# A change to a kernel

A Trainium2 kernel in Tile. Each change is traced through the code before it is run; then its result is given, and at the end why.

## The inputs

From the reference program:

~~~python
D_MODEL = 1024
BATCH = 1
SEQ = 1024
DEPTH = 2
N_MIXERS = 2
N_A = (DEPTH + N_MIXERS - 1) // N_MIXERS
N_B = DEPTH // N_MIXERS
RWKV_HEAD = 64
RWKV_HEADS = D_MODEL // RWKV_HEAD
D_DECAY_LORA = max(32, int(round(1.8 * D_MODEL ** 0.5 / 32)) * 32)
D_AAA_LORA = max(32, int(round(1.8 * D_MODEL ** 0.5 / 32)) * 32)
D_MV_LORA = max(32, int(round(1.3 * D_MODEL ** 0.5 / 32)) * 32)
D_GATE_LORA = max(32, int(round(0.6 * D_MODEL ** 0.8 / 32)) * 32)
GN_EPS = RWKV_HEAD * 1e-5
ATT_HEADS = 16
ATT_HEAD_DIM = D_MODEL // ATT_HEADS
KV_LATENT = 128
IDX_HEADS = 8
IDX_DIM = 64
TOPK_MAX = 256
TOPK_DIV = 4
Q_BLOCK = 128
DSA_PROJ = ATT_HEADS * ATT_HEAD_DIM + KV_LATENT + IDX_HEADS * IDX_DIM + IDX_DIM + IDX_HEADS
REL_BUCKETS = 32
REL_MAX_DIST = 128
FFN_HIDDEN = -(-8 * D_MODEL // (3 * 256)) * 256
DEEPNORM_ALPHA = (2 * DEPTH) ** 0.25
DEEPNORM_BETA = (8 * DEPTH) ** -0.25
LN_EPS = 1e-5
kernel_name = 'hybrid_rwkv7_dsa_deepnorm_adaln'
~~~

The reference program's inputs, by name, type and shape:

~~~text
x: float32 [1, 1024, 1024]
c: float32 [1, 1024]
ada_w: float32 [2, 1024, 6144]
ada_b: float32 [2, 6144]
ln_g: float32 [2, 2, 1024]
ln_b: float32 [2, 2, 1024]
ffn_w_in: float32 [2, 1024, 5632]
ffn_w_out: float32 [2, 2816, 1024]
rwkv_mu: float32 [1, 6, 1024]
rwkv_w_rkv: float32 [1, 3, 1024, 1024]
rwkv_w0: float32 [1, 1024]
rwkv_w1: float32 [1, 1024, 64]
rwkv_w2: float32 [1, 64, 1024]
rwkv_a0: float32 [1, 1024]
rwkv_a1: float32 [1, 1024, 64]
rwkv_a2: float32 [1, 64, 1024]
rwkv_v0: float32 [0, 1024]
rwkv_v1: float32 [0, 1024, 32]
rwkv_v2: float32 [0, 32, 1024]
rwkv_g1: float32 [1, 1024, 160]
rwkv_g2: float32 [1, 160, 1024]
rwkv_k_k: float32 [1, 1024]
rwkv_k_a: float32 [1, 1024]
rwkv_r_k: float32 [1, 16, 64]
rwkv_lnx_g: float32 [1, 1024]
rwkv_lnx_b: float32 [1, 1024]
rwkv_w_out: float32 [1, 1024, 1024]
dsa_w_in: float32 [1, 1024, 1736]
dsa_kv_norm: float32 [1, 128]
dsa_w_uk: float32 [1, 16, 64, 128]
dsa_w_uv: float32 [1, 16, 128, 64]
dsa_w_out: float32 [1, 1024, 1024]
rel_bias: float32 [32, 16]
~~~

## The kernel

This version passes the check below. Parts that the changes do not touch are left out, as marked.

~~~python
import math
from contextlib import ExitStack
import numpy as np
import concourse.bass as bass
import concourse.tile as tile
from concourse import mybir
from concourse._compat import with_exitstack
F32 = mybir.dt.float32
F32R = mybir.dt.float32r
BF16 = mybir.dt.bfloat16
I32 = mybir.dt.int32
I16 = mybir.dt.int16
AF = mybir.ActivationFunctionType
OP = mybir.AluOpType
AX = mybir.AxisListType
PSUM = bass.MemoryType.PSUM
P = 128
T = 1024
D = 1024
KT = D // P
HN = 512
NTT = HN // P
FH = 2816
FT = FH // P
LAG = 3
MH = 3
C0 = 9
RST = 4
GA = (1, 3, 5)
NH = 4
HPS = 4
KAPPA = math.exp(-0.5)
ALPHA = 4.0 ** 0.25
LN_EPS = 1e-5
GN_EPS = 64e-5
RMS_EPS = 1e-6
NEG = -1.0e30
LOWEST = -3.0e38
TOPK = 256
C_ID, C_CEN, C_M, C_M64, C_RST, C_CS, C_CN, C_BLK, C_E4 = 0, 128, 256, 512, 576, 640, 768, 896, 1024
C_ALL = 1025
def constants():
# ... lines 43 to 67 left out
    return a, oh
def dap(ap, off, dims):
    return bass.AP(tensor=ap.tensor, offset=ap.offset + off, ap=[list(d) for d in dims])
@with_exitstack
def trunk(ctx, tc, a, out):
    nc = tc.nc
    S = ctx.enter_context
    def pool(st, name, bufs=1, space=None, side=None):
        kw = {} if space is None else {"space": space}
        if side:
            kw["side"] = side
        return st.enter_context(tc.tile_pool(name=name, bufs=bufs, reuse_waits="tile", **kw))
    cp = pool(ctx, "const")
    wp = pool(ctx, "w")
    cur = []
    def banks(st, name, **bufs):
        cur.append((pool(st, name, space=PSUM), bufs))
        st.callback(cur.pop)
    def psx(tag):
        p, bufs = cur[-1]
        return p.tile([P, 512], F32, tag=tag, bufs=bufs[tag], name="ps" + tag)
# ... lines 89 to 91 left out
    V = nc.vector
    A = nc.scalar
    G = nc.gpsimd
    dma = nc.sync.dma_start
    dma2 = nc.gpsimd.dma_start
    def act(o, i, f=AF.Identity, **kw):
        return A.activation(o, i, f, **kw)
    lastv, lastg = [None], [None]
    def sub(eng, lo, x, hi):
        i = eng.tensor_tensor(lo, x, hi.bitcast(F32), op=OP.subtract)
        (lastv if eng is V else lastg)[0] = i
    def hilo(hi, lo, x, eng=G):
        V.tensor_scalar(hi, x, 1.0, None, op0=OP.mult)
        sub(eng, lo, x, hi)
    def gmul(o, x, y):
        G.tensor_tensor(o, x, y, op=OP.mult)
    cst = cp.tile([P, C_ALL], F32, name="cst")
# ... lines 109 to 111 left out
    vf = cp.tile([P, NV1 + NV2 + 48], F32, name="vf")
    modf = cp.tile([P, 2, 48], F32, name="modf")
    sa = ExitStack()
    banks(sa, "psA", t=2,u=1,g=3,l=2)
    csr = cp.tile([P, 8, 32], F32, name="csr")
    st0 = wp.tile([P, 1024], F32, tag="wst", bufs=3, name="wst")
# ... lines 118 to 125 left out
    def vec_loads():
        rows = lambda nm, off, k: dap(a[nm], off, [[P, k], [1, P]])
        yield dma(r1[0:48, :], rows("rwkv_mu", 0, 48))
        yield dma(r2[64:112, :], rows("ada_b", 0, 48))
        n = 48
        for nm in ("rwkv_w0", "rwkv_a0", "rwkv_k_k", "rwkv_k_a", "rwkv_r_k"):
            yield dma(r1[n:n + 8, :], rows(nm, 0, 8))
            n += 8
        for nm in ("rwkv_lnx_g", "rwkv_lnx_b"):
            for b in range(2):
                yield dma(r1[n:n + 8, 64 * b:64 * b + 64], dap(a[nm], P * b, [[256, 4], [64, 2], [1, 64]]))
            n += 8
        yield dma(r2[0:32, :], rows("ln_g", 0, 32))
        yield dma(r2[32:64, :], rows("ln_b", 0, 32))
        yield dma(r3[0:48, :], rows("ada_b", 6 * D, 48))
    def vec_turn():
        pt = pst()
        nc.tensor.transpose(pt[:, 0:NV1], r1[:NV1, :], ident[:NV1, :NV1])
        nc.tensor.transpose(pt[:, NV1:NV1 + NV2], r2[:NV2, :], ident[:NV2, :NV2])
        nc.tensor.transpose(pt[:, NV1 + NV2:NV1 + NV2 + 48], r3[:48, :], ident[:48, :48])
        V.tensor_copy(vf, pt[:, 0:264])
        V.tensor_scalar(ommu, mu, -1.0, 1.0, op0=OP.mult, op1=OP.add)
        V.tensor_scalar(omka, kav, -1.0, 1.0, op0=OP.mult, op1=OP.add)
# ... lines 149 to 153 left out
    ommu = cp.tile([P, 48], F32, name="ommu")
    omka = cp.tile([P, 8], F32, name="omka")
    ones = cp.tile([P, 1], F32, name="ones")
    V.memset(ones, 1.0)
    mhalf = cp.tile([P, 8], F32, name="mhalf")
    V.memset(mhalf, -0.5)
    gne = cp.tile([P, 1], F32, name="gne")
# ... lines 161 to 163 left out
    def wst():
        return wp.tile([P, 1024], F32, tag="wst", bufs=3, name="wst")
    def split(st, n=1024, step=512):
        hi, lo = [], []
        for c in range(0, n, step):
            m = min(step, n - c)
            h_ = wp.tile([P, 512], F32R, tag="whi", bufs=6, name="whi")
            l_ = wp.tile([P, 512], F32R, tag="wlo", bufs=6, name="wlo")
            A.copy(h_[:, :m], st[:, c:c + m])
            sub(low[0], l_[:, :m], st[:, c:c + m], h_[:, :m])
            low.append(low.pop(0))
            hi.append(h_)
            lo.append(l_)
        return hi, lo
    def wcols(w, off, ld, ncol=P):
        st = wst()
        dma(st[:, :KT * ncol].rearrange("p (k n) -> p k n", n=ncol), dap(w, off, [[ld, P], [P * ld, KT], [1, ncol]]))
        kp = 512 // ncol
        hi, lo = split(st, KT * ncol, kp * ncol)
        v = lambda t: [t[k // kp][:, k % kp * ncol:k % kp * ncol + ncol] for k in range(KT)]
        return v(hi), v(lo)
    def wrows(w, k0, nk, col, ld, perm=False):
        st = wst()
        st3 = st[:, :nk * 512].rearrange("p (k n) -> p k n", n=512)
        if perm:
            for b in range(2):
                dma(st3[64 * b:64 * b + 64], dap(w, (k0 + b) * P * ld + col, [[ld, 64], [64 * ld, 2], [1, 512]]))
        else:
            dma(st3, dap(w, k0 * P * ld + col, [[ld, P], [P * ld, nk], [1, 512]]))
        hi, lo = split(st, nk * 512)
        return hi, lo
    def mm3(o, lh, ll, rh, rl, first, last):
        mm(o, lh, rh, start=first, stop=False)
        mm(o, lh, rl, start=False, stop=False)
        mm(o, ll, rh, start=False, stop=last)
    bank = ["g"]
    def proj_fm(w, off, ld, xhi, xlo, ncol=P, c=slice(0, 512)):
        wh, wl = wcols(w, off, ld, ncol)
        o = psx(bank[0])
        for k in range(KT):
            mm3(o[:ncol, c], wh[k], wl[k], xhi[k][:, c], xlo[k][:, c], k == 0, k == KT - 1)
        return o
    modd = [tc.dram_tile([48, P], F32, name=f"modd{l}") for l in range(2)]
    def ada_mm(o, st, k0):
        for i, s_ in enumerate(st):
            k = k0 + i
            q = 32 * (k % 4)
            mm(o[q:q + 32, :], csr[:, k, :], s_, start=k < 4, stop=k >= 4, skip_group_check=True)
    def ada_out(l, j, o, tmp):
        pm = tmp()
        A.copy(pm, o)
        mp = pst()
        for i in range(4):
            mm(mp[:, i:i + 1], pm[:, i * P:(i + 1) * P], e4, start=i == 0, stop=True, skip_group_check=True)
        V.tensor_tensor(modf[:, l, j * 4:j * 4 + 4], mp[:, 0:4], adb[l][:, j * 4:j * 4 + 4], op=OP.add)
    def ada(l, j0, j1, stage, tmp):
        for j in range(j0, j1):
            o = psx("l")
            for k2 in range(4):
                st = stage()
                dma(st.rearrange("p (k n) -> p k n", n=512),
                    dap(a["ada_w"], l * D * 6 * D + 2 * k2 * P * 6 * D + j * 512, [[6 * D, P], [P * 6 * D, 2], [1, 512]]))
                ada_mm(o, (st[:, 0:512], st[:, 512:1024]), 2 * k2)
                if k2 < 3:
                    yield
            ada_out(l, j, o, tmp)
            yield
    def take(gen, n=1000):
        for _ in range(n):
            if next(gen, gen) is gen:
                return
    es = [slice(0, 64), slice(64, 128)]
    def weave(ga, na, gb, nb):
        ia = ib = 0
        while ga or gb:
            if ga and (not gb or ia * nb <= ib * na):
                ia += 1
                ga = None if next(ga, ga) is ga else ga
            else:
                ib += 1
                gb = None if next(gb, gb) is gb else gb
    def ada_v(l, j, stage, tmp):
        acc = tmp()
        for k2 in range(4):
            st = stage()
            dma(st.rearrange("p (k n) -> p k n", n=512),
                dap(a["ada_w"], l * D * 6 * D + 2 * k2 * P * 6 * D + j * 512, [[6 * D, P], [P * 6 * D, 2], [1, 512]]))
            for i in range(2):
                k = 2 * k2 + i
                if k == 0:
                    V.tensor_scalar(acc, st[:, 0:512], csr[:, 0, 0:1], None, op0=OP.mult)
                else:
                    V.scalar_tensor_tensor(acc, st[:, i * 512:i * 512 + 512], csr[:, k, 0:1], acc, op0=OP.mult, op1=OP.add)
        mp = pst()
        for i in range(4):
            mm(mp[:, i:i + 1], acc[:, i * P:(i + 1) * P], ones, start=i == 0, stop=True, skip_group_check=True)
        V.tensor_tensor(modf[:, l, j * 4:j * 4 + 4], mp[:, 0:4], adb[l][:, j * 4:j * 4 + 4], op=OP.add)
    def ada_done(l, tmp, c0=0, c1=48):
        pt = pst()
        n = c1 - c0
        nc.tensor.transpose(pt[:n, :P], modf[:, l, c0:c1], ident)
        r = tmp()[:n, :P]
        V.tensor_copy(r, pt[:n, :P])
        dma(modd[l][c0:c1, :], r)
    hsc = cp.tile([P, 4, 8], F32, name="hsc")
    hbi = cp.tile([P, 4, 8], F32, name="hbi")
    def hin_vec(l, s):
        i = 2 * l + s
        sh = modf[:, l, 24 * s:24 * s + 8]
        sc = modf[:, l, 24 * s + 8:24 * s + 16]
        pl, p_s = (i - 1) // 2, (i - 1) % 2
        V.scalar_tensor_tensor(hsc[:, i, :], sc, 1.0, lng(pl, p_s), op0=OP.add, op1=OP.mult)
        V.scalar_tensor_tensor(hbi[:, i, :], sc, 1.0, lnb(pl, p_s), op0=OP.add, op1=OP.mult)
        V.tensor_tensor(hbi[:, i, :], hbi[:, i, :], sh, op=OP.add)
    BW = 384
    bsd = tc.dram_tile([16, P * (BW + 1)], F32, name="bsd")
    def bias_table(tile_):
        st, gr = wst(), tile_()[0:16, 0:BW]
        rb_, oh_ = st[0:32, 0:16], st[0:32, 128:512]
        dma(rb_, a["rel_bias"])
        dma(oh_, a["onehot"])
        o = pst()
        mm(o[:16, 0:BW], rb_, oh_, start=True, stop=True)
        V.tensor_copy(gr, o[:16, 0:BW])
        for q in range(0, P, 16):
            yield dma(bsd.rearrange("h (q i) -> h q i", i=BW + 1)[:, q:q + 16, 0:BW], gr[:, None, :].to_broadcast([16, 16, BW]))
    zd = [[tc.dram_tile([HN, D], F32, name=f"z{i}_{h}") for h in range(2)] for i in range(3)]
    bkd = [tc.dram_tile([P, KT, 2, HN], F32, name=f"bkd{h}") for h in range(2)]
# ... lines 292 to 298 left out
    def g2_order():
        for e in range(2):
            for b in range(2):
                dma(dap(g2d, e * P + b * 64, [[D, 160], [256, 4], [1, 64]]), dap(a["rwkv_g2"], e * 64 + b * P, [[D, 160], [256, 4], [1, 64]]))
    f1 = cp.tile([P, KT, 16], F32, name="f1")
    f2 = cp.tile([P, KT, 16], F32, name="f2")
    hcar = cp.tile([P, KT], F32, name="hcar")
    def ptile(p1, tag="tmp", bufs=7):
        return p1.tile([P, HN], F32, tag=tag, bufs=bufs, name=tag)
    def mixer(hf, p1, h):
        def mix(m, ft, *tag):
            t = ptile(p1, *tag)
            act(t, h[ft][:, 1:513], scale=ommu[:, m * 8 + ft:m * 8 + ft + 1])
            if m == 5 and hf == 0:
                u = ptile(p1, *tag)
                G.tensor_scalar(u, h[ft][:, 0:512], mu[:, m * 8 + ft:m * 8 + ft + 1], None, op0=OP.mult)
                G.tensor_tensor(t, t, u, op=OP.add)
                return t
            V.scalar_tensor_tensor(t, h[ft][:, 0:512], mu[:, m * 8 + ft:m * 8 + ft + 1], t, op0=OP.mult, op1=OP.add)
            return t
        return mix
    def rwkv_head(hf, p1, pr, res, xq=None):
        h = [p1.tile([P, 513], F32, tag="h", bufs=8, name="h") for _ in range(KT)]
# ... lines 322 to 326 left out
        lr = lambda: pr.tile([P, 1024], F32, tag="lr", bufs=2, name="lr")
# ... lines 328 to 332 left out
        gb_ = pr.tile([P, KT, 32], F32, tag="lr2", name="lr2")
        dma(gb_, dap(a["rwkv_g1"], 128, [[160, P], [160 * P, KT], [1, 32]]))
        def turn(tt, q, xt):
            pt = pst()
            for i in range(4):
                nc.tensor.transpose(pt[:, i * P:(i + 1) * P], xt[:, i * P:(i + 1) * P], ident)
            for i in range(4):
                ft = q * 4 + i
                ho, hi_ = h[ft][:, 1 + tt * P:1 + (tt + 1) * P], pt[:, i * P:(i + 1) * P]
                if (tt if hf == 0 else q) % 2 == 0:
                    act(ho, hi_, scale=hsc[:, 0, ft:ft + 1], bias=hbi[:, 0, ft:ft + 1])
                else:
                    V.tensor_scalar(ho, hi_, hsc[:, 0, ft:ft + 1], hbi[:, 0, ft:ft + 1], op0=OP.mult, op1=OP.add)
        if hf == 0:
            yield
        else:
            for tt in range(NTT):
                xt = wst()
                dma(xt, a["x"][0, hf * HN + tt * P:hf * HN + tt * P + P, :])
                for q in range(2):
                    turn(tt, q, xt[:, q * 512:q * 512 + 512])
                yield
        mix = mixer(hf, p1, h)
        pa, pg, pg2 = psx("l"), psx("l"), psx("ut"[hf])
        for ft in range(KT):
            if hf == 0 and ft % 4 == 0:
                for tt in range(NTT):
                    turn(tt, ft // 4, xq[ft // 4][tt])
# ... lines 361 to 368 left out
            if ft % 2 == 1:
                yield
        tw, ta = ptile(pr, "tw", 1), ptile(pr, "ta", 1)
        act(tw[0:64, :], pa[0:64, :], AF.Tanh)
# ... lines 373 to 379 left out
        res += [h, tw, ta]
        yield
    def rwkv_proj(hf, p1, head, between, betweenv):
        tmp = lambda tag="tmp", bufs=7: ptile(p1, tag, bufs)
        h, tw, ta = head
        mix = mixer(hf, p1, h)
        def mix2(m, hook=None):
            hi, lo = [], []
            for ft in range(KT):
                if ft == MH and hook:
                    hook()
                t = mix(m, ft, *(("sp", 4) if m == 1 else ()))
                hi.append(p1.tile([P, HN], F32R, tag="xs", bufs=20, name="xs"))
                lo.append(p1.tile([P, HN], F32R, tag="xs", bufs=20, name="xs"))
                hilo(hi[ft], lo[ft], t, V if ft % 3 == 2 else G)
            return hi, lo
# ... lines 396 to 399 left out
        def low_rank_in():
            res = []
            for t, nm in ((tw, "rwkv_w2"), (ta, "rwkv_a2")):
                xs = [p1.tile([P, HN], F32R, tag="xs", bufs=20, name="xs") for _ in range(2)]
# ... lines 404 to 406 left out
                for c in range(0, D, 512):
                    h_ = wp.tile([P, 512], F32R, tag="whi", bufs=6, name="whi")
# ... lines 409 to 414 left out
        def low_rank_out(lw, la):
            def prod(xs, w, _, ft):
                o = psx("l")
                w_ = w[ft // 4][:, ft % 4 * P:ft % 4 * P + P]
                mm(o, w_, xs[0], start=True, stop=False)
                mm(o, w_, xs[1], start=False, stop=True)
                return o
            for ft in range(KT):
# ... lines 423 to 426 left out
                av.append(p1.tile([P, HN], F32, tag="ak", bufs=16, name="av"))
# ... lines 428 to 431 left out
                d = p1.tile([P, 8, 65], F32, tag="d", bufs=8, name="d")
# ... lines 433 to 435 left out
        def spill(arr, t):
            if arr in "bk":
                for e in range(2):
                    dma(bkd[hf][64 * e:64 * e + 64, spill.ft, "bk".index(arr) ^ e, :], t[64 * e:64 * e + 64, :])
            else:
                dma(vad[hf][:, "var".index(arr), spill.ft, :], t)
# ... lines 442 to 446 left out
        def k_act(fts):
            last = sig[0]
            for ft in fts:
                with tc.issue_after(last.ins):
                    last = act(rn[ft], rn[ft], AF.Ln)
            with tc.issue_after(last.ins):
                for ft in fts:
                    act(rn[ft], rn[ft], AF.Exp, scale=-0.5)
                    em.append(p1.tile([P, 8, 65], F32, tag="em", bufs=2, name="em"))
                    act(em[ft], dd[ft], AF.Exp, scale=KAPPA)
                    sig[0] = act(dd[ft], dd[ft], AF.Exp, scale=-KAPPA)
        def k_rests(fts):
            k_act(fts)
            for ft in fts:
                k_rest(ft, em[ft])
# ... lines 462 to 489 left out
        for ft in range(KT):
            o = proj_fm(a["rwkv_w_rkv"], D * D + ft * P, D, xh, xl)
            kt.append(p1.tile([P, HN], F32, tag="ak", bufs=16, name="kt"))
# ... lines 493 to 530 left out
    def tinv_dve(hf, tp):
        for b in range(2):
            n_ = tp.tile([P, 32, 32], F32, tag="tn", name="tn")
            x_ = tp.tile([P, 32, 32], F32, tag="tx", name="tx")
# ... lines 535 to 538 left out
            for s in range(31):
                m = 31 - s
                t_ = tp.tile([P, 256], F32, tag="tt", bufs=1, name="tt")
# ... lines 542 to 548 left out
            xt = tp.tile([P, 32, 32], F32, tag="tn", name="tn")
# ... lines 550 to 552 left out
    def tinv_merge(hf, g, tp):
        n1, t1, t2 = (tp.tile([P, 8, 32], F32, tag=f"m{i}", name=f"m{i}") for i in range(3))
# ... lines 555 to 560 left out
        for lh in (n1, t1):
            r_ = tp.tile([P, 8, 32], F32, tag="mr", bufs=2, name="mr")
# ... lines 563 to 571 left out
    def load_bkar(hf, c, cbk, car):
        t = slice(c * 64, c * 64 + 64)
        fl = lambda v: v.rearrange("p a f t -> p (a f) t")
        dma(fl(cbk), fl(bkd[hf][:, :, :, t]))
        for e in range(2):
            dma(fl(car[64 * e:64 * e + 64, :, :, e, :]), fl(vad[hf][64 * e:64 * e + 64, 1:3, :, t]))
    with ExitStack() as st:
# ... lines 579 to 585 left out
        def first_chunk():
            sr.close()
            p = pool(sc0, "chunk0")
            c0.append((p.tile([P, KT, 2, 64], F32, name="ctbk0"), p.tile([P, 2, KT, 2, 64], F32, name="ctar0")))
            cbk, car = c0[0]
            G.memset(car[64:128, :, :, 0, :], 0.0)
            G.memset(car[0:64, :, :, 1, :], 0.0)
            load_bkar(0, 0, cbk, car)
# ... lines 594 to 597 left out
        def betweenv(i):
            take(ti[1], 4)
            if i % 2:
                tinv_merge(0, i // 2, tpA)
        def between0(i):
            if i < 8:
                take(ad, 2)
            if 8 <= i < 16:
                take(hg[1], 1)
# ... lines 607 to 624 left out
        def first(src):
            n1[0] += 1
            t = ptile(p1, "ak", 16) if n1[0] <= 16 else p1.tile([P, HN], F32R, tag="xs", bufs=20, name="xs").bitcast(F32)
            dma(t, src)
            take(vl, 1)
            return t
        def ada_tiles(j):
            return [first(dap(a["ada_w"], k * P * 6 * D + j * 512, [[6 * D, P], [1, 512]])) for k in range(KT)]
        def x_tiles(q):
            xq[q] += [first(a["x"][0, tt * P:tt * P + P, q * 512:q * 512 + 512]) for tt in range(NTT)]
        def ada_first(js, ws):
            for j, w in zip(js, ws):
                o = psx("g")
                ada_mm(o, w, 0)
                ada_out(0, j, o, tmp_)
            c = slice(js[0] * 4, js[0] * 4 + 4)
            V.tensor_scalar(hsc[:, 0, c], modf[:, 0, js[1] * 4:js[1] * 4 + 4], 1.0, None, op0=OP.add)
            V.tensor_copy(hbi[:, 0, c], modf[:, 0, js[0] * 4:js[0] * 4 + 4])
# ... lines 643 to 662 left out
    def ln_tiles(l, s, big):
        g = gbp.tile([P, D], F32, tag="G", name="G")
        dma(g, dap(modd[l], (24 * s + 16) * P, [[0, P], [1, D]]))
        if 2 * l + s == 0:
            return g, None, None
        i = 2 * l + s - 1
        lg, lb = big(), big()
        dma(lg, dap(a["ln_g"], i * D, [[0, P], [1, D]]))
        dma(lb, dap(a["ln_b"], i * D, [[0, P], [1, D]]))
        V.tensor_scalar(lg, lg, ALPHA, None, op0=OP.mult)
        V.tensor_scalar(lb, lb, ALPHA, None, op0=OP.mult)
        return g, lg, lb
    def resid(l, s, hf, tt, lnt, r=None):
        held = r is not None
        if not held:
            r = p2.tile([P, D], F32, tag="R", bufs=2, name="R") if l + s == 0 else rtile()
# ... lines 679 to 688 left out
    def evac_y(r, o, n, lnt, tp):
        t = tp()
        V.scalar_tensor_tensor(t, lnt[0][:, n * 512:n * 512 + 512], 1.0, o, op0=OP.add, op1=OP.mult)
        V.tensor_tensor(r[:, n * 512:n * 512 + 512], r[:, n * 512:n * 512 + 512], t, op=OP.add)
    def layernorm(l, s, hf, tt, r, tp, eng=V):
        st6 = tp.tile([P, 2, 6], F32, tag="st6", bufs=2, name="st6")
        for n in range(2):
            V.bn_stats(st6[:, n, :], r[:, n * 512:n * 512 + 512])
        mv = tp.tile([P, 4], F32, tag="mv", bufs=2, name="mv")
# ... lines 698 to 712 left out
    NK = [(n, k2) for n in range(2) for k2 in range(KT // 2)]
    def out_pair(w, l, s, hf, q, xh, xl, c, lnt, rr, tp, bk, perm=False, order=NK):
        c = [slice(c + i * P, c + i * P + P) for i in range(2)]
        o = {}
        for n, k2 in order:
# ... lines 718 to 725 left out
            if k2 == KT // 2 - 1:
                for i in range(2):
                    evac_y(rr[2 * q + i], o[n][i], n, lnt, lambda: tp.tile([P, 512], F32, tag="yt", bufs=2, name="yt"))
# ... lines 729 to 731 left out
    def hint():
        return hp.tile([P, HN], F32R, tag="hin", bufs=16, name="hin")
    def hf32():
        return hp.tile([P, HN], F32, tag="hf32", bufs=2, name="hf32")
    def big():
        return bp[0].tile([P, D], F32, tag="z4", bufs=8, name="z4")
    bp = []
    def rtile():
        return rz.tile([P, D], F32, tag="R", bufs=4, name="R")
    def hin_prep(i, hf, zt=None, hook=None):
# ... lines 742 to 747 left out
        for ft in range(KT):
# ... lines 749 to 753 left out
            t = hp.tile([P, HN], F32, tag="hf32", bufs=2, name="hf32")
# ... lines 755 to 760 left out
    def hin_pair(i, q, zt, hi, lo):
        for f0 in range(0, KT, 2):
            pt = pst()
            for f in range(2):
                for j in range(2):
                    nc.tensor.transpose(pt[:, (2 * f + j) * P:(2 * f + j + 1) * P], zt[2 * q + j][:, (f0 + f) * P:(f0 + f + 1) * P], ident)
            for f in range(2):
                ft, c, o = f0 + f, slice(q * 256, q * 256 + 256), pt[:, f * 256:f * 256 + 256]
                t = hp.tile([P, HN], F32, tag="hf32", bufs=2, name="hf32")[:, 0:256]
                act(hi[ft][:, c], o, scale=hsc[:, i, ft:ft + 1], bias=hbi[:, i, ft:ft + 1])
                V.tensor_scalar(t, o, hsc[:, i, ft:ft + 1], hbi[:, i, ft:ft + 1], op0=OP.mult, op1=OP.add)
                (G if f else V).tensor_tensor(lo[ft][:, c], t, hi[ft][:, c].bitcast(F32), op=OP.subtract)
# ... lines 773 to 776 left out
    if True:
        pc = pool(sc, "core")
        yq_tile = lambda: p2.tile([P, KT, 256], F32, tag="yq", bufs=2, name="yq")
        yqs = {0: yq_tile()}
        uv, ttp, ctv = [], [], []
        for i in range(2):
            uv.append(pc.tile([P, 2, KT, 64], F32, name=f"uv{i}"))
            ttp.append(pc.tile([P, KT, 2, 64], F32, name=f"ttp{i}"))
            ctv.append(pc.tile([P, KT, 64], F32, name=f"ctv{i}"))
            if i == 0:
                lz = [pc.tile([P, KT, 2, 64], F32, name="lz0")]
                first_g1 = [pc.tile([P, 2, P], F32, tag="g10", bufs=4, name="g1") for _ in range(4)]
                first_bk = [pc.tile([P, 4, 2, 64], F32, tag="bk0", bufs=2, name="bk") for _ in range(2)]
        s_cur = pc.tile([P, KT, 64], F32, tag="S", bufs=2, name="S")
        lz.append(pc.tile([P, KT, 2, 64], F32, name="lz1"))
        c0.append((pc.tile([P, KT, 2, 64], F32, name="ctbk1"), pc.tile([P, 2, KT, 2, 64], F32, name="ctar1")))
# ... lines 793 to 800 left out
        def load_chunk(hf, c):
            (cbk, cv, car), tt_ = ct[c % 2], ttp[c % 2]
            dma(cv, vad[hf][:, 0, :, c * 64:c * 64 + 64])
            if hf + c:
                load_bkar(hf, c, cbk, car)
            for e in range(2):
                for r, j in ((0, 0), (32, 32)):
                    last = dma(tt_[64 * e + r:64 * e + r + 32, :, e, j:],
                               dap(tsd[hf], (c * 16 + e) * 4096 + r * 64 + j, [[64, 32], [2 * 4096, KT], [1, 64 - j]]))
            return last
        def pre_chunk(hf, c):
# ... lines 812 to 815 left out
            for p in range(0, KT, 2):
# ... lines 817 to 820 left out
                g = first_g1.pop() if first_g1 else pc.tile([P, 2, P], F32, tag=f"g1{c % 2}", bufs=4, name="g1")
# ... lines 822 to 828 left out
            for p in range(0, KT, 4):
# ... lines 830 to 832 left out
                b = first_bk.pop() if first_bk else pc.tile([P, 4, 2, 64], F32, tag=f"bk{c % 2}", bufs=2, name="bk")
# ... lines 834 to 845 left out
        def chain_chunk(hf, c, g1, bk, yq, state):
# ... lines 847 to 854 left out
            zs = pc.tile([P, KT, 64], F32, tag=f"zs{c % 2}", bufs=1, name="zs")
# ... lines 856 to 863 left out
            if gc < 15:
# ... lines 865 to 868 left out
                s_new = pc.tile([P, KT, 64], F32, tag="S", bufs=2, name="S")
                fac = pc.tile([P, KT], F32, tag="fac", bufs=2, name="fac")
# ... lines 871 to 886 left out
        def norm(o, y3, yn=None):
            sq = p2.tile([P, KT, 64], F32, tag="sq", bufs=1, name="sq")
            act(sq.rearrange("p a i -> p (a i)"), o, AF.Square)
            rv = p2.tile([P, KT], F32, tag="rv", bufs=2, name="rv")
# ... lines 891 to 893 left out
            yn = yn or p2.tile([P, KT, 64], F32, tag="yn", bufs=1, name="yn")
# ... lines 895 to 899 left out
        def post_q(hf, q, yq, oh, ol):
            t0 = q * 256
            sg = p2.tile([P, 2, 256], F32, tag="sg", bufs=1, name="sg")
            dma(sg[:, 0, :], sgd[hf][0:128, t0:t0 + 256])
            dma(sg[0:96, 1, :], dap(sgd[hf], 128 * HN + t0, [[0, 3], [HN, 32], [1, 256]]))
            sh, sl = (p2.tile([P, 2, 256], F32R, tag=nm, bufs=1, name=nm) for nm in ("sgh", "sgl"))
# ... lines 906 to 915 left out
            for c in range(0, D, 512):
                h_ = wp.tile([P, 512], F32R, tag="whi", bufs=6, name="whi")
# ... lines 918 to 921 left out
            for ft in range(KT):
                if ft % 2 == 0:
                    bo = p2.tile([P, 2, 256], F32, tag="bo", bufs=3, name="bo")
# ... lines 925 to 929 left out
                r2 = p2.tile([P, 256], F32, tag="r2", bufs=2, name="r2")
                V.scalar_tensor_tensor(r2, yq[:, ft, :], lxg[:, ft:ft + 1], bo[:, ft % 2, :], op0=OP.mult, op1=OP.add)
                V.scalar_tensor_tensor(r2, r2, lxb[:, ft:ft + 1], o, op0=OP.add, op1=OP.mult)
                oh.append(p2.tile([P, 256], F32R, tag="oq", bufs=16, name="oq"))
                ol.append(p2.tile([P, 256], F32R, tag="oq", bufs=16, name="oq"))
                A.copy(oh[ft], r2)
                V.tensor_tensor(ol[ft], r2, oh[ft].bitcast(F32), op=OP.subtract)
                if ft % 2 == 1:
                    yield
        def tail(hf, q, yq):
            oh, ol = [], []
            yield from post_q(hf, q, yq, oh, ol)
            if q == 0:
                lnt[hf] = ln_tiles(0, 0, None)
            rr = {2 * q + i: resid(0, 0, hf, 2 * q + i, lnt[hf]) for i in range(2)}
            yield from out_pair(a["rwkv_w_out"], 0, 0, hf, q, oh, ol, 0, lnt[hf], rr, p2, (otag[0] * 2, otag[0] * 2), True)
        lnt = {}
        state = [s_cur]
        bg = []
        otag = ["o"]
        def back(n=1, keep=0):
            with tc.issue_after(gate[0].ins):
                for _ in range(n):
                    while len(bg) > keep and next(bg[0], bg) is bg:
                        bg.pop(0)
        late = []
# ... lines 956 to 958 left out
        for gc in range(17):
# ... lines 960 to 962 left out
            if gc < 16:
                if c % 4 == 0:
                    yqs[gc // 4] = yqs.get(gc // 4) or yq_tile()
                late.append(chain_chunk(hf, c, *pre, yqs[gc // 4], state))
            if gc == 16:
                (o, y3), = prev
                yr = p2.tile([P, KT, 64], F32, tag="yn", bufs=1, name="yn")
# ... lines 970 to 973 left out
            if gc == 14:
                zt = [rtile() for _ in range(NTT)]
                for tt in range(NTT):
                    dma(zt[tt], zd[0][0][tt * P:tt * P + P, :])
            if gc and c % 4 == 0:
                q = gc // 4 - 1
                bg.append(tail(q // 2, q % 2, yqs[q]))
            if gc < 15:
                pre = pre_chunk((gc + 1) // 8, (gc + 1) % 8)
            if gc < 14:
                ld = load_chunk((gc + 2) // 8, (gc + 2) % 8)
                if gc == 1:
                    gate[0] = ld
            if 1 <= gc < 5:
                tinv_merge(1, gc - 1, pc)
# ... lines 989 to 996 left out
    def rest(gate):
        for _ in range(RST):
            if bg and next(bg[0], bg) is bg:
                bg.pop()
                s2.close()
                bp.append(pool(ctx, "big", side="right"))
    FG = ((0, 8), (8, 15), (15, 22))
    NPAIR = 5
    bt = []
    def ffn(l, hfs, zt, step=lambda gate: None, x=None, pairs=False):
        with ExitStack() as st:
            tp = pool(st, f"ffn{l}{hfs[0]}")
            yt = lambda: tp.tile([P, 512], F32, tag="yt", bufs=2, name="yt")
            win, wo = a["ffn_w_in"], a["ffn_w_out"]
            bi, bo_ = l * D * 2 * FH, l * FH * D
            def gate_up(j, c, h_, l_):
                og = proj_fm(win, bi + j * P, 2 * FH, *x, c=c)
                sl = tp.tile([P, HN], F32, tag="sl", bufs=2, name="sl")
                act(sl[:, c], og[:, c], AF.Silu)
                ou = proj_fm(win, bi + FH + j * P, 2 * FH, *x, c=c)
                V.tensor_tensor(sl[:, c], sl[:, c], ou[:, c], op=OP.mult)
                hilo(h_[:, c], l_[:, c], sl[:, c], V)
            for hf in hfs:
                for g, (j0, j1) in enumerate(FG):
                    hh, hl = [], []
                    hid = lambda: tp.tile([P, HN], F32R, tag="hid", bufs=16, name="hid")
                    if g == 0 and pairs:
                        for q in range(2):
                            if q:
                                hin_pair(2 * l + 1, q, zt, *x)
                            for j in range(NPAIR):
# ... lines 1028 to 1031 left out
                                step(hl[j])
                    after = lastg[0]
                    for j in range(j0 + len(hh), j1):
                        hh.append(hid())
                        hl.append(hid())
                        gate_up(j, slice(0, HN), hh[-1], hl[-1])
                        step(hl[-1])
                        if l == 0 and hf == 0 and j in (4, 6):
                            ada_v(0, 8 + j // 2, big, yt)
                            if j == 6:
                                ada_done(0, yt, 40, 48)
                        if l == 0 and hf == 0 and j >= 8 and j % 2 == 0:
                            ada_v(1, j // 2 - 4, big, yt)
                        if l == 0 and hf == 1 and j < 10 and j % 2 == 0:
                            ada_v(1, 7 + j // 2, big, yt)
                        if l == 0 and hf == 1 and j == 10:
                            ada_done(1, yt)
                            hin_vec(1, 0)
                            hin_vec(1, 1)
                            bt.append(bias_table(hf32))
                        if l == 0 and hf == 1 and j >= 10:
                            take(bt[0], 1)
                    if g == 0:
                        lnt = ln_tiles(l, 1, big)
                        with tc.issue_after(after.ins) if pairs else ExitStack():
                            rr = [resid(l, 1, hf, tt, lnt, zt[tt] if hf == hfs[0] else None) for tt in range(NTT)]
                    if g == 2 and hf != hfs[-1]:
                        x = hin_prep(2 * l + 1, hf + 1)
                    for tt2, n in ([(None, 0), (None, 1)] if g < 2 or l == 0 else [(0, 0), (0, 1), (1, 0), (1, 1)]):
                        tts = range(NTT) if tt2 is None else range(2 * tt2, 2 * tt2 + 2)
                        o = quad() if tt2 is None else [psg(), psx("gx"[n])]
                        for k2 in range(0, j1 - j0, 2):
                            nk = min(2, j1 - j0 - k2)
                            wh, wl = wrows(wo, j0 + k2, nk, bo_ + n * 512, D)
                            step(wl[0])
                            for i_, tt in enumerate(tts):
                                for i in range(nk):
                                    k = k2 + i
                                    mm3(o[i_], hh[k][:, tt * P:tt * P + P], hl[k][:, tt * P:tt * P + P],
                                        wh[i], wl[i], k == 0, k == j1 - j0 - 1)
                        for i_, tt in enumerate(tts):
                            evac_y(rr[tt], o[i_], n, lnt, yt)
                        if tt2 is not None and n == 1:
                            if l == 1 and tt2 == 0:
                                fin.clear()
                                for nm in ("ln_g", "ln_b"):
                                    fin.append(big())
                                    dma(fin[-1], dap(a[nm], 3 * D, [[0, P], [1, D]]))
                            for tt in tts:
                                if l == 1 and hf == 0 and tt2 == 1:
                                    pend.append((l, 1, hf, tt, rr[tt]))
                                else:
# ... lines 1084 to 1088 left out
    LDW = 1736
# ... lines 1090 to 1093 left out
    with kw:
        ak = pool(kw, "attkeep")
        ckvh = ak.tile([P, 8, P], F32R, name="ckvh")
        ckvl = ak.tile([P, 8, P], F32R, name="ckvl")
        ckh = ak.tile([P, T], F32R, name="ckh")
        ckl = ak.tile([P, T], F32R, name="ckl")
        msk = {}
        for b in range(2, 8):
            msk[b] = ak.tile([P, (b + 1) * P], F32, name=f"sc{b}")
        msk[0] = cst[:, C_CN:C_CN + P]
        msk[1] = ak.tile([P, 256], F32, name="mk1")
        V.memset(msk[1][:, 0:128], 0.0)
        V.tensor_copy(msk[1][:, 128:256], cst[:, C_CN:C_CN + P])
        EV = (9, 3)
        def dsa_proj(hf, tp, kih, kil, kvn, step):
            xh, xl = hin_prep(2, hf)
            dt = lambda: tp.tile([P, HN], F32, tag="dt", bufs=3, name="dt")
# ... lines 1111 to 1117 left out
            wt = tp.tile([P, HN], F32, tag="wt", name="wt")
# ... lines 1119 to 1122 left out
            wix = tp.tile([P, 32], F32, tag="wix", bufs=2, name="wix")
            V.tensor_copy(wix, pt[:, 0:32])
            qi = []
            for i in range(4):
                o = proj_fm(win, 1152 + i * P, LDW, xh, xl)
                h_ = tp.tile([P, HN], F32R, tag="qi", bufs=8, name="qi")
                l_ = tp.tile([P, HN], F32R, tag="qi", bufs=8, name="qi")
# ... lines 1130 to 1132 left out
            def latent():
# ... lines 1134 to 1139 left out
                st_ = tp.tile([P, 12], F32, tag="rms", bufs=2, name="rms")
                jk = tp.tile([P, P], F32, tag="jk", bufs=2, name="jk")
# ... lines 1142 to 1157 left out
            def query(ft):
                o = proj_fm(win, ft * P, LDW, xh, xl)
                t = dt()
                A.copy(t, o)
                dma(qd[hf][ft], t)
                step(t)
# ... lines 1164 to 1166 left out
            for b in range(hf * 4, hf * 4 + 4):
# ... lines 1168 to 1172 left out
                for h in range(8):
                    if h % EV[hf] == EV[hf] - 1 and left:
                        query(left.pop(0))
                    r0 = 64 * (h % 2)
                    qh, ql = (q[r0:r0 + 64, tl] for q in qi[h // 2])
                    wcol = wix[:, (b - hf * 4) * 8 + h:(b - hf * 4) * 8 + h + 1]
                    for s0, s1 in zip(cut, cut[1:]):
                        o = psg()
                        mm3(o[:, :s1 - s0], qh, ql, kih[r0:r0 + 64, s0:s1], kil[r0:r0 + 64, s0:s1], True, True)
                        rl = tp.tile([P, 512], F32, tag="rl", bufs=3, name="rl")
# ... lines 1183 to 1195 left out
        def topk(hf):
            bl = [b for b in range(hf * 4, hf * 4 + 4) if b >= 2]
            n = len(bl)
            key, fl, cd, gi = (ak.tile([P, n], I32, tag=f"{nm}{hf}", name=nm) for nm in ("key", "fl", "cd", "gi"))
            ct_ = ak.tile([P, n], F32, tag=f"ct{hf}", name="ct_")
            cf, kf, gf = cd.bitcast(F32), fl.bitcast(F32), gi.bitcast(F32)
            jb = big().bitcast(BF16)
            yield
            k16 = []
            room = 0
            for b in bl:
                w = (b + 1) * P
                if room < w:
                    t, room = big().bitcast(I16), 2 * T
                k = t[:, 2 * T - room:2 * T - room + w]
                room -= w
                x = msk[b].bitcast(I32)
                i_ = big().bitcast(I32)[:, :w]
                V.tensor_scalar(i_, x, 31, 0x7fffffff, op0=OP.arith_shift_right, op1=OP.bitwise_and)
                V.tensor_tensor(i_, i_, x, op=OP.bitwise_xor)
                V.tensor_copy(k, i_.bitcast(I16)[:, 1::2])
                k16.append(k)
            def count(src):
                for i, b in enumerate(bl):
                    w = (b + 1) * P
                    V.tensor_scalar(jb[:, :w], src[i], cf[:, i:i + 1], 0.0, op0=OP.is_ge, op1=OP.add, accum_out=ct_[:, i:i + 1])
            th2 = ak.tile([P, n], F32, tag=f"th2{hf}", name="th2")
            nb = ak.tile([P, n], F32, tag=f"nb{hf}", name="nb")
            ja = big().bitcast(BF16)
            for i, b in enumerate(bl):
                V.memset(th2[:, i:i + 1], 2.0 * TOPK - (b + 1) * P - 0.5)
            V.memset(kf, 2.0 ** 15)
            V.memset(nb, 0.5)
            for bit in range(15, -1, -1):
# ... lines 1230 to 1233 left out
                if bit:
                    V.tensor_scalar(nb, kf, 0.5 - 2.0 ** (bit - 1), None, op0=OP.add)
                yield
            V.tensor_scalar(kf, kf, -1.0, None, op0=OP.mult)
            V.tensor_copy(key, kf)
# ... lines 1239 to 1242 left out
            for bit in range(15, -1, -1):
# ... lines 1244 to 1247 left out
                V.tensor_tensor(fl, fl, gi, op=OP.bitwise_xor)
                yield
            for i, b in enumerate(bl):
                w = (b + 1) * P
                th = kf[:, i:i + 1]
                V.tensor_scalar(jb[:, :w], msk[b], th, 0.0, op0=OP.is_gt, op1=OP.add, accum_out=ct_[:, i:i + 1])
                V.tensor_scalar(ct_[:, i:i + 1], ct_[:, i:i + 1], -1.0, float(TOPK), op0=OP.mult, op1=OP.add)
                eq = big()
                V.tensor_scalar(eq[:, :w], msk[b], th, None, op0=OP.is_equal)
                V.tensor_tensor_scan(eq[:, :w], eq[:, :w], eq[:, :w], 0.0, op0=OP.add, op1=OP.max)
# ... lines 1258 to 1260 left out
                V.tensor_scalar(msk[b], msk[b], -1.0, -NEG, op0=OP.add, op1=OP.mult)
            yield
        def hook(gen, per=1, first=True):
            if first:
                next(gen)
            def step(gate):
                with tc.issue_after(lastv[0].ins):
                    take(gen, per)
            return step
        def attention(hf):
            with ExitStack() as st:
# ... lines 1272 to 1274 left out
                def load_q(p):
                    q = hf32()
                    dma(q, qd[hf][p])
                    qh = tp.tile([P, HN], F32R, tag="qh", bufs=2, name="qh") if p else hint()
                    ql = tp.tile([P, HN], F32R, tag="ql", bufs=2, name="ql") if p else hint()
                    hilo(qh, ql, q)
                    return qh, ql
                def recip(p, sm):
                    V.reciprocal(sm[:, 8:16], sm[:, 0:8])
                    pt = psx("tu"[hf])
                    nc.tensor.transpose(pt[:8, :P], sm[:, 8:16], ident)
                    rc = tp.tile([P, 256], F32, tag="mb", bufs=3, name="rc")[0:8, :P]
                    V.tensor_copy(rc, pt[:8, :P])
                    dma(rcd[hf][p], rc)
                    rb = tp.tile([P, 4, P], F32, tag="rb", name="rb")
                    for e in range(2):
                        dma(rb[64 * e:64 * e + 64], dap(rcd[hf], p * 8 * P + e * P, [[0, 64], [2 * P, 4], [1, P]]))
                    return rb
                def finish(p, rb, oT):
                    rbf = rb.rearrange("p a b -> p (a b)")
                    V.tensor_tensor(rbf, rbf, oT, op=OP.mult)
                    oh.append(hint())
                    ol.append(hint())
                    hilo(oh[p], ol[p], rbf, V if p >= KT - 2 else G)
                q_, end, cps = load_q(0), None, {}
                for p in range(KT):
                    qh, ql = q_
                    uk = tp.tile([P, P], F32, tag="uk", bufs=1, name="uk") if p else wst()[:, 0:P]
                    dma(uk, dap(a["dsa_w_uk"], p * P * P, [[P, P], [1, P]]))
                    if p:
                        ukh = tp.tile([P, P], F32R, tag="ukh", bufs=1, name="ukh")
                        ukl = tp.tile([P, P], F32R, tag="ukl", bufs=1, name="ukl")
# ... lines 1307 to 1310 left out
                    uvw = tp.tile([P, 2, 64], F32, tag="uvw", bufs=1, name="uvw")
                    dma(uvw, dap(a["dsa_w_uv"], 2 * p * P * 64, [[64, P], [P * 64, 2], [1, 64]]))
                    bias = tp.tile([P, 2, 256], F32, tag="bias", bufs=2, name="bias") if p else hf32().rearrange("p (a n) -> p a n", a=2)
                    dma(bias, dap(bsd, 2 * p * P * (BW + 1) + 127, [[BW, P], [P * (BW + 1), 2], [1, 256]]))
                    sm = tp.tile([P, 16], F32, tag="sm", bufs=2, name="sm")
                    ols = []
                    for e in range(2):
# ... lines 1318 to 1327 left out
                        lh = tp.tile([P, HN], F32R, tag="lh", bufs=2, name="lh")
                        ll = tp.tile([P, HN], F32R, tag="ll", bufs=2, name="ll")
# ... lines 1330 to 1332 left out
                        for bi in range(4):
# ... lines 1334 to 1337 left out
                            mb = tp.tile([P, 256], F32, tag="mb", bufs=3, name="mb")
                            G.tensor_tensor(mb[:, 256 - w:], msk[b][:, n - w:n], bias[:, e, 256 - w:], op=OP.add)
                            lg = big()
                            mx = tp.tile([P, 4], F32, tag="mx", bufs=8, name="mx")
# ... lines 1342 to 1359 left out
                        for s in range(nb[3]):
# ... lines 1361 to 1367 left out
                            ph = tp.tile([P, 512], F32R, tag="ph", bufs=5, name="ph")
                            pl = tp.tile([P, 512], F32R, tag="ph", bufs=5, name="pl")
# ... lines 1370 to 1379 left out
                        ols.append(tp.tile([P, HN], F32, tag="ols", bufs=2, name="ols"))
# ... lines 1381 to 1402 left out
        with ExitStack() as st:
            tp = pool(st, "dsaproj")
            kvn = tp.tile([P, P], F32, name="kvn")
            dma(kvn, dap(a["dsa_kv_norm"], 0, [[0, P], [1, P]]))
            kih = tp.tile([P, T], F32R, name="kih")
            kil = tp.tile([P, T], F32R, name="kil")
# ... lines 1409 to 1424 left out
_INS = ['x', 'c', 'ada_w', 'ada_b', 'ln_g', 'ln_b', 'ffn_w_in', 'ffn_w_out', 'rwkv_mu', 'rwkv_w_rkv', 'rwkv_w0', 'rwkv_w1',
        'rwkv_w2', 'rwkv_a0', 'rwkv_a1', 'rwkv_a2', 'rwkv_g1', 'rwkv_g2', 'rwkv_k_k', 'rwkv_k_a', 'rwkv_r_k', 'rwkv_lnx_g',
        'rwkv_lnx_b', 'rwkv_w_out', 'dsa_w_in', 'dsa_kv_norm', 'dsa_w_uk', 'dsa_w_uv', 'dsa_w_out', 'rel_bias']
def kernel(**inputs):
# ... lines 1429 to 1437 left out
    for name, v in arrays.items():
        named[f"in_{name}_dram"] = v
        args[name] = nc.dram_tensor(f"in_{name}_dram", v.shape, mybir.dt.from_np(v.dtype), kind="ExternalInput").ap()
    out = nc.dram_tensor("out_0_dram", (1, T, D), F32, kind="ExternalOutput").ap()
# ... lines 1442 to 1446 left out
~~~

## The check

Each version is built for the chip and then run in the instruction-level simulator with its race detector on. The run must end, and the outputs must be finite and agree with the reference within bounds. A version can fail by a data race, a semaphore race, a deadlock, NaN or inf, wrong values, a read of memory that it has not written, or a refusal by the build. The simulator fills memory that was never written with NaN and refuses most reads of bytes that still belong to an earlier tile. Tile gives a tile its slot at its first write; tiles of one tag take their slots in the order in which the code first writes them, while other ready work may be reordered; a deadlock over slots is found when the kernel is built.

## Change 1, to the kernel above

~~~diff
--- before.py
+++ after.py
@@ -96,7 +96,7 @@
     dma2 = nc.gpsimd.dma_start
     def act(o, i, f=AF.Identity, **kw):
         return A.activation(o, i, f, **kw)
-    lastv, lastg = [None], [None]
+    lastv, lastg, lastw = [None], [None], [None]
     def sub(eng, lo, x, hi):
         i = eng.tensor_tensor(lo, x, hi.bitcast(F32), op=OP.subtract)
         (lastv if eng is V else lastg)[0] = i
@@ -177,7 +177,7 @@
         return hi, lo
     def wcols(w, off, ld, ncol=P):
         st = wst()
-        dma(st[:, :KT * ncol].rearrange("p (k n) -> p k n", n=ncol), dap(w, off, [[ld, P], [P * ld, KT], [1, ncol]]))
+        lastw[0] = dma(st[:, :KT * ncol].rearrange("p (k n) -> p k n", n=ncol), dap(w, off, [[ld, P], [P * ld, KT], [1, ncol]]))
         kp = 512 // ncol
         hi, lo = split(st, KT * ncol, kp * ncol)
         v = lambda t: [t[k // kp][:, k % kp * ncol:k % kp * ncol + ncol] for k in range(KT)]
@@ -254,10 +254,13 @@
                     V.tensor_scalar(acc, st[:, 0:512], csr[:, 0, 0:1], None, op0=OP.mult)
                 else:
                     V.scalar_tensor_tensor(acc, st[:, i * 512:i * 512 + 512], csr[:, k, 0:1], acc, op0=OP.mult, op1=OP.add)
+            if k2 < 3:
+                yield
         mp = pst()
         for i in range(4):
             mm(mp[:, i:i + 1], acc[:, i * P:(i + 1) * P], ones, start=i == 0, stop=True, skip_group_check=True)
         V.tensor_tensor(modf[:, l, j * 4:j * 4 + 4], mp[:, 0:4], adb[l][:, j * 4:j * 4 + 4], op=OP.add)
+        yield
     def ada_done(l, tmp, c0=0, c1=48):
         pt = pst()
         n = c1 - c0
@@ -1002,7 +1005,19 @@
                 bp.append(pool(ctx, "big", side="right"))
     FG = ((0, 8), (8, 15), (15, 22))
     NPAIR = 5
-    bt = []
+    def beside():
+        for j in (10, 11):
+            yield from ada_v(0, j, big, hf32)
+        ada_done(0, hf32, 40, 48)
+        for j in range(12):
+            yield from ada_v(1, j, big, hf32)
+        ada_done(1, hf32)
+        hin_vec(1, 0)
+        hin_vec(1, 1)
+        for _ in bias_table(hf32):
+            yield
+            yield
+    side = beside()
     def ffn(l, hfs, zt, step=lambda gate: None, x=None, pairs=False):
         with ExitStack() as st:
             tp = pool(st, f"ffn{l}{hfs[0]}")
@@ -1036,21 +1051,9 @@
                         hl.append(hid())
                         gate_up(j, slice(0, HN), hh[-1], hl[-1])
                         step(hl[-1])
-                        if l == 0 and hf == 0 and j in (4, 6):
-                            ada_v(0, 8 + j // 2, big, yt)
-                            if j == 6:
-                                ada_done(0, yt, 40, 48)
-                        if l == 0 and hf == 0 and j >= 8 and j % 2 == 0:
-                            ada_v(1, j // 2 - 4, big, yt)
-                        if l == 0 and hf == 1 and j < 10 and j % 2 == 0:
-                            ada_v(1, 7 + j // 2, big, yt)
-                        if l == 0 and hf == 1 and j == 10:
-                            ada_done(1, yt)
-                            hin_vec(1, 0)
-                            hin_vec(1, 1)
-                            bt.append(bias_table(hf32))
-                        if l == 0 and hf == 1 and j >= 10:
-                            take(bt[0], 1)
+                        if l == 0:
+                            with tc.issue_after(lastw[0].ins):
+                                take(side, 2 if (hf or j > 3) else 0)
                     if g == 0:
                         lnt = ln_tiles(l, 1, big)
                         with tc.issue_after(after.ins) if pairs else ExitStack():
~~~

### Trace

Step 1. The hunks, in order.
- `lastw` is a new one-element list.
- `wcols` stores its load instruction in `lastw[0]`.
- `ada_v` becomes a generator: it yields after k2 = 0, 1, 2 and once more after the write to `modf`. `acc` (from `tmp()`) now lives across yields.
- `bt` is replaced by `beside()` and `side`. This generator runs `ada_v(0, 10)`, `ada_v(0, 11)`, `ada_done(0, hf32, 40, 48)`, twelve `ada_v(1, j)`, `ada_done(1, hf32)`, two `hin_vec`, then `bias_table` with two yields per DMA. It uses tags `z4` (8 slots) and `hf32` (2 slots), a `pst` bank, `modf`, `modd` and `bsd`.
- In `ffn`, the placed calls go away. For l = 0 each j runs `take(side, 2 if (hf or j > 3) else 0)` under `tc.issue_after(lastw[0].ins)`.

Step 2. `issue_after` and `lastw`. `gate_up` calls `proj_fm` twice, and each call reaches `wcols`, so `lastw[0]` is set before the first take. The load is on `nc.sync`, so the edge reaches only sync DMAs traced inside the block: the ada_w stages, the modd store and the bias stores. The anchor was traced earlier. It needs a `wst` slot, whose readers are splits also traced earlier, so the edge points backward and makes no cycle.

Step 3. Does every caller of `ada_v` iterate it? The printed callers were the four removed lines in `ffn`, and the new ones all use `yield from`. `between1` and parts of other blocks are left out, so a hidden caller cannot be excluded. `ada_v` used stages from `big`, and that pool opens only in `rest`, which makes a call before then unlikely. No finding is drawn.

Step 4. Is the `big` pool open at the first take? `big()` reads `bp[0]`, appended when the last `bg` entry ends inside `rest`. The old code first called `ada_v(0, 8 + 4 // 2, big, yt)` at j = 4, after `step(hl[-1])`. The new code first advances `side` at j = 4, after the same `step`. With n = 0, `take` performs no `next`, so j = 0..3 are inert. The pool state is that of the old first use.

Step 5. `hf32` slots. `acc` holds one of two across up to four nexts. Inside the j loop for l = 0 no other printed line takes `hf32`; `evac_y` uses `yt`. `hin_prep(2 * l + 1, hf + 1)` at g = 2 of half 0 does take `hf32`. By then the nexts are j = 4..21, 18 × 2 = 36 = 9 × 4, so nine `ada_v` calls are complete and no `acc` is open. `ada_done` takes `hf32` only between calls. Later `gr` is held through the bias stores, all of which lie inside half 1's j loop. No slot cycle appears.

Step 6. Total supply of nexts. Yields: 2 × 4 + 12 × 4 + 8 × 2 = 72. Supply: 36 from half 0 and 22 × 2 = 44 from half 1, together 80. The generator finishes. Layer 1's `ada_done` and `hin_vec` run at next 57. Half 0 has given 36 and half 1's j = 0..9 another 20, so next 57 falls at j = 10 of half 1, the old place. Layer 1's vectors and bias table are ready before layer 1.

Step 7. The same count at the early deadline. Who reads modd[0] rows 40..47? After the j loop of g = 0, `lnt = ln_tiles(l, 1, big)` runs `dma(g, dap(modd[l], (24 * s + 16) * P, [[0, P], [1, D]]))`. With s = 1 the offset is 40 · 128 and the length is 1024, exactly rows 40..47. The printed writer is `ada_done(0, hf32, 40, 48)`, through `dma(modd[l][c0:c1, :], r)`.
FG[0] is (0, 8), so j runs 0..7 before that read, and takes are non-zero at j = 4, 5, 6, 7.
- j = 4: next 1 does k2 = 0 of chunk 10; next 2 does k2 = 1.
- j = 5: next 3 does k2 = 2; next 4 does k2 = 3, the four ones-matmuls and the write of modf[:, 0, 40:44], then stops at the trailing `yield`.
- j = 6: next 5 and next 6 do k2 = 0 and 1 of chunk 11.
- j = 7: next 7 does k2 = 2; next 8 does k2 = 3 and the write of modf[:, 0, 44:48], then stops at the trailing `yield` inside `ada_v`.
`ada_done(0, hf32, 40, 48)` is reached only on next 9, at j = 8, which belongs to g = 1. `ln_tiles(0, 1, big)` is traced before it.

Step 8. Can anything close this? Does `take` perform one extra `next`? Its loop is `for _ in range(n)` with a single `next`, so no. Would `pairs` help for l = 0? It would start the plain loop at j = 5 and make fewer takes, so no. Could an earlier hidden `ada_done(0, ...)` have stored rows 40..47? Columns 40..47 of `modf` for layer 0 come from chunks 10 and 11, which the old code computed at j = 4 and 6 and stored right after with range 40 to 48. An earlier transpose over those columns would itself have read unwritten `modf`. The defaults c0, c1 were narrowed for that reason. Could the scheduler move the store ahead of the load? Dependencies follow traced order: the load comes first, so the later store is ordered behind it as write after read. Semaphores are therefore consistent and there is no race; the load simply sees bytes with no writer.

Step 9. What follows from the load. `g` becomes `lnt[0]`, and `evac_y` computes `(lnt[0] + 1.0) * o` for half 0's first group. The simulator's unwritten fill is NaN, so the residual rows would become NaN later. The first event is the DMA read of never-written DRAM rows; NaN in an output is its consequence.

Step 10. Remaining places. `acc` at [P, 512] fits `hf32`, and `r = tmp()[:n, :P]` fits with n = 8 and 48. `bias_table` takes `tile_()[0:16, 0:BW]` as before. The accumulation is VectorE SBUF work on legal operands. The matmuls into `mp` are traced unbroken after `pst()`, with no yield between the bank's write and its read.

Step 11. Weighing. The one finding holds on every schedule: the store of modd[0] rows 40..47 is one `next` too late for the gate load in `ln_tiles(0, 1, big)`. The forecast is a read of never-written memory, with NaN as the alternative label for the same fault.

Verdict before the run: it reads memory that it has not written, or goes out of bounds (chance of passing: 4 in 100).

### Result

The version produced NaN or inf.

~~~text
NonfiniteError: modd0_85 has 131072 nan elements, 100%
~~~

## Trying a fix

Step 7 found this fault. The 131072 NaN elements of `modd0_85` are 128 partitions times the 1024 elements of rows 40..47. The trailing `yield` in `ada_v` sets it off; a repair must put `ada_done(0, hf32, 40, 48)` inside next 8 and leave later counts unchanged.

~~~diff
--- before.py
+++ after.py
@@ -261,5 +261,4 @@
             mm(mp[:, i:i + 1], acc[:, i * P:(i + 1) * P], ones, start=i == 0, stop=True, skip_group_check=True)
         V.tensor_tensor(modf[:, l, j * 4:j * 4 + 4], mp[:, 0:4], adb[l][:, j * 4:j * 4 + 4], op=OP.add)
-        yield
     def ada_done(l, tmp, c0=0, c1=48):
         pt = pst()
@@ -1007,9 +1006,12 @@
     NPAIR = 5
     def beside():
-        for j in (10, 11):
-            yield from ada_v(0, j, big, hf32)
+        yield from ada_v(0, 10, big, hf32)
+        yield
+        yield from ada_v(0, 11, big, hf32)
         ada_done(0, hf32, 40, 48)
+        yield
         for j in range(12):
             yield from ada_v(1, j, big, hf32)
+            yield
         ada_done(1, hf32)
         hin_vec(1, 0)
~~~

Next 8, at j = 7, now finishes chunk 11 and stores rows 40..47 before `ln_tiles(0, 1, big)` is traced. The total stays 72 yields, and 36 nexts still end on a whole chunk before `hin_prep`. Next 8 uses both `hf32` slots, `acc` and then `r`, but `acc` is already read by its matmuls. The remaining risk is an ordering fault that the NaN hid in left-out lines. Chance of passing: 87 in 100.

The patched version passed the check.

The run confirms that the store of rows 40..47 now precedes the load, and no slot or ordering fault came up behind it; the patched version was not run on a chip. The patch cures the fault. It adds no edge, keeps the generator and its 72 yields, and gives up only the pause between chunk 11 and its `ada_done`. The two edits passed together, so neither is proven alone. The text before the run says that a repair must put `ada_done(0, hf32, 40, 48)` inside next 8 and leave later counts unchanged. That is only one way: the fault is gone wherever the store is traced before `ln_tiles(0, 1, big)`.

## Why change 1 failed

The deciding rule is program order: Tile tracks dependencies as the code traces them, so a store traced after a load is ordered behind it and cannot supply its bytes. In a generator, code after a `yield` is traced only on the following advance. Before the change, `ada_done(0, yt, 40, 48)` was called outright at j = 6, ahead of `ln_tiles`. On a chip the gate would be read from stale DRAM bytes, which by the code's order is harm; not run.

The trace in hindsight. The fault was forecast rightly, but the class put first was an unwritten read; the simulator reported it as NaN, which the trace named as the alternative. Step 7 decided it. The counts of steps 5 and 6 hold: 36 advances in half 0, 72 yields against 80 supplied, and next 57 at j = 10 of half 1. Three side statements are false, and none bears on the verdict. Steps 1 and 2 leave out that `bias_table` also takes a `wst` slot and issues two sync loads, `dma(rb_, a["rel_bias"])` and `dma(oh_, a["onehot"])`, which the edge to `lastw[0]` reaches too. Step 8 says that the defaults were narrowed, but `c0=0, c1=48` is the full range; only the call's arguments 40 and 48 are narrow, and the reason given is a guess. Step 3 counts four removed lines as callers of `ada_v`, but the diff removes three such calls; the step also rested on left-out lines. The first result settles that no hidden earlier store filled rows 40..47 with finite values, since every loaded element was NaN. Step 9's later NaN residual was not reached. The pass of the patched version shows no second fault behind the first.

To carry over. When direct calls become a generator advanced a fixed number of times per iteration, count the advances up to each reader's deadline, and remember that code after the last `yield` of a sub-generator runs only on the next advance.
